# A change to a kernel

A Trainium2 kernel in raw Bass for eight cores. Each change is traced through the code before it is run; then its result is given, and at the end why.

## The inputs

From the reference program:

~~~python
D_MODEL = 2048
BATCH = 1
SEQ = 256
DEPTH = 1
GLA_HEADS = 4
GLA_DK = D_MODEL // 2
GLA_DV = D_MODEL
GLA_HK = GLA_DK // GLA_HEADS
GLA_HV = GLA_DV // GLA_HEADS
GLA_GATE_RANK = 16
GLA_TAU = 16.0
GLA_CHUNK = 64
NSA_HEADS = 16
NSA_KV_HEADS = 4
NSA_GROUP = NSA_HEADS // NSA_KV_HEADS
NSA_HD = D_MODEL // NSA_HEADS
CMP_STRIDE = 16
CMP_LEN = 2 * CMP_STRIDE
CMP_HIDDEN = 256
SLC_BLOCK = 64
SLC_TOPN = 16
WINDOW = 512
NSA_Q_BLOCK = 32
D_FF = ((8 * D_MODEL // 3 + 255) // 256) * 256
IN_SPLIT_SIZES = (GLA_DK, GLA_DK, GLA_DV, GLA_DV, GLA_GATE_RANK,
                  NSA_HEADS * NSA_HD, 6 * NSA_KV_HEADS * NSA_HD, 3 * NSA_HEADS,
                  2 * D_MODEL)
IN_WIDTH = sum(IN_SPLIT_SIZES)
NEG_INF = -1e30
RMS_EPS = 1e-6
kernel_name = 'hybrid_gla_nsa_block'
_drawn_inputs = setup_inputs
def setup_inputs(seed: int = 0) -> dict:
    key = jax.random.key(seed)
    ks = jax.random.split(key, 24)
    L = DEPTH
    f32 = jnp.float32
    def nrm(k, shape, fan_in):
        return jax.random.normal(k, shape, f32) * (fan_in ** -0.5)
    def gain(k, shape):
        return 1.0 + 0.02 * jax.random.normal(k, shape, f32)
    cin = CMP_LEN * NSA_HD
    return {
        'x': jax.random.normal(ks[0], (BATCH, SEQ, D_MODEL), f32),
        'g_mix': gain(ks[1], (L, D_MODEL)),
        'w_in': nrm(ks[2], (L, D_MODEL, IN_WIDTH), D_MODEL),
        'w_gla_gate': nrm(ks[3], (L, GLA_GATE_RANK, GLA_DK), GLA_GATE_RANK),
        'b_gla_gate': 0.1 * jax.random.normal(ks[4], (L, GLA_DK), f32),
        'g_gla_out': gain(ks[5], (L, GLA_HV)),
        'pe_cmp_k': 0.1 * jax.random.normal(ks[6], (L, CMP_LEN, NSA_HD), f32),
        'w_cmp_k1': nrm(ks[7], (L, cin, CMP_HIDDEN), cin),
        'w_cmp_k2': nrm(ks[8], (L, CMP_HIDDEN, NSA_HD), CMP_HIDDEN),
        'pe_cmp_v': 0.1 * jax.random.normal(ks[9], (L, CMP_LEN, NSA_HD), f32),
        'w_cmp_v1': nrm(ks[10], (L, cin, CMP_HIDDEN), cin),
        'w_cmp_v2': nrm(ks[11], (L, CMP_HIDDEN, NSA_HD), CMP_HIDDEN),
        'w_proj_gla': nrm(ks[12], (L, GLA_DV, D_MODEL), GLA_DV),
        'w_proj_nsa': nrm(ks[13], (L, NSA_HEADS * NSA_HD, D_MODEL), NSA_HEADS * NSA_HD),
        'w_out': nrm(ks[14], (L, D_MODEL, D_MODEL), D_MODEL),
        'g_ffn': gain(ks[15], (L, D_MODEL)),
        'w_ffn_gate': nrm(ks[16], (L, D_MODEL, D_FF), D_MODEL),
        'w_ffn_up': nrm(ks[17], (L, D_MODEL, D_FF), D_MODEL),
        'w_ffn_down': nrm(ks[18], (L, D_FF, D_MODEL), D_FF),
        'g_final': gain(ks[19], (D_MODEL,)),
    }
def setup_inputs(seed=0):
    import zlib
    import numpy as np
    out = dict(_drawn_inputs(seed))
    spreads = {}
    factors = {'g_mix': 3.653,
     'b_gla_gate': 3.927,
     'g_gla_out': 8.0,
     'pe_cmp_k': 23.838,
     'pe_cmp_v': 25.093,
     'g_ffn': 11.899,
     'g_final': 8.485}
    for name, (base, spread) in spreads.items():
        noise = np.random.default_rng([zlib.crc32(name.encode()), seed]).standard_normal(out[name].shape)
        drawn = base * np.exp(spread * noise) if base else spread * noise
        out[name] = jnp.asarray(drawn.astype(out[name].dtype))
    for name, factor in factors.items():
        out[name] = (out[name] * factor).astype(out[name].dtype)
    return out
~~~

## The kernel

This version passes the check below. Parts that the changes do not touch are left out, as marked.

~~~python
from contextlib import ExitStack
import numpy as np
import concourse.bass as bass
from concourse import mybir
F32 = mybir.dt.float32
F32R = mybir.dt.float32r
I32 = mybir.dt.int32
ALU = mybir.AluOpType
ACT = mybir.ActivationFunctionType
AX = mybir.AxisListType
CORES = 8
OWNERS = 4
P = 128
SEQ = 256
NT = SEQ // P
T = SEQ // OWNERS
D = 2048
KT = D // P
COL = 512
J = P // T
U = D // (J * COL)
# ... lines 22 to 24 left out
HK, HV = GLA_DK // GLA_HEADS, GLA_DV // GLA_HEADS
# ... lines 26 to 28 left out
HEADS, KV_HEADS, HD = 16, 4, 128
# ... lines 30 to 33 left out
HALF = 64
ITEMS = KV_HEADS * GROUP * T // P
PER_KV = ITEMS // KV_HEADS
# ... lines 37 to 48 left out
SB = 2048
SLOTS, MORE = 8, 6
FFN = 6
def unit_table():
    table = dict(gq=(J, COL, KT))
    for name in ("gr", "nq", "mga", "gv", "mgb", "pgla", "pnsa", "wout"):
        table |= {f"{name}{u}": (J, COL, KT) for u in range(U)}
    for n in range(FFN):
        width = min(COL, (D_FF - n * J * COL) // J)
        table |= {f"fg{n}": (J, width, KT), f"fu{n}": (J, width, KT)}
    return table | {f"down{u}": (J, COL, KT_FF) for u in range(U)}
UNITS = unit_table()
UNIT = {name: u for u, name in enumerate(UNITS)}
UNIT_BLOCKS = {name: g * w * k // SB for name, (g, w, k) in UNITS.items()}
OWN = [(name, b) for name in UNITS for b in range(UNIT_BLOCKS[name])]
# ... lines 64 to 66 left out
KV_BLOCKS = COL * KT // SB
STEPS = len(KV_STREAM) * KV_BLOCKS
OWN_LEAD, OWN_STEPS, OWN_NSA = 8, 88, 16
CMP_BLOCKS = 2 * CMP_LEN * CMP_HIDDEN // SB
CMP_FROM = 19
TP = {name: n for n, name in enumerate(
    ["sum_in", "h_own0", "h_own1", *(f"h{i}" for i in range(KT // 2)), "glr", "ngate", "gq", "g_gla", "gla",
     *(f"u{n}" for n in range(KT // 2)), "nq0", "nq1", "hidden", "og0", "og1", "hidden_T", "k_cmp", "v_cmp",
     *(f"p{i}{x}" for i in range(ITEMS) for x in "ab"), "merged0", "merged1", "x1_0", "x1_1", "sum_ffn",
     "g_fin0", "g_fin1", *(f"act{n}" for n in range(FFN)), "sum_out"])}
TP_READY = {name: n + 1 for n, name in enumerate(n for n in TP if n != "hidden")}
CONSTS = dict(ident=P, same_token=P, causal_bias=SEQ, cmp_bias=STRIDE, cmp_valid=STRIDE, gla_mask=NT * GLA_HEADS * T,
              own_slice=OWNERS, chunk_before=NCH, chunk_upto=NCH)
FIRST = CONSTS["ident"] + CONSTS["same_token"]
C_GMIX, C_GFFN, C_BG, C_PEK, C_PEV = 0, KT, 2 * KT, 2 * KT + GF, 2 * KT + GF + CMP_LEN
NPAR = C_PEV + CMP_LEN
def own_of_step(s):
    first, end = (OWN_LEAD + (OWN_STEPS - OWN_LEAD) * i // STEPS for i in (s, s + 1))
    return range(first, end)
def stream_order():
    order = [("own", o) for o in range(OWN_LEAD)]
    for s in range(STEPS):
        order += [("own", o) for o in own_of_step(s)] + [("kv", s)]
        if CMP_FROM <= s < CMP_FROM + CMP_BLOCKS:
            order.append(("cmp", s - CMP_FROM))
    return order + [("own", o) for o in range(OWN_STEPS, len(OWN))]
ORDER = stream_order()
PLACE = {entry: n for n, entry in enumerate(ORDER)}
LAST_BLOCK = {OWN[i][0] if kind == "own" else KV_STREAM[i // KV_BLOCKS] if kind == "kv" else "hidden": n
# ... lines 96 to 102 stand in the diff
    for n in range(SINGLES):
        freed[n % SLOTS // 2] = max(freed.get(n % SLOTS // 2, 0), n + 1)
    order, held, places = sorted(freed, key=lambda d: (freed[d], -d)), {d: 0 for d in freed}, []
    for m in range(PAIRS):
        d = order[m % DOUBLE_SLOTS]
        after = freed[d] if m < DOUBLE_SLOTS else SINGLES + 2 * (m - DOUBLE_SLOTS) + 2
        places.append((d, held[d], after))
# ... lines 110 to 119 stand in the diff
            return nc.alloc_sbuf_tensor_at(name, list(shape), dt, offset=offset)
        def region(size):
            r = base[0]
            base[0] += -(-size // 32) * 32
            return r
        def sb(name, *shape, dt=F32):
            return at(name, shape, region(4 * int(np.prod(shape[1:]))), dt)
        K = 1024
        const_first, const_rest = sb("const_first", P, FIRST), sb("const_rest", P, sum(CONSTS.values()) - FIRST)
        const, column = {}, 0
        for n, w in CONSTS.items():
            tensor, c = (const_first, column) if column < FIRST else (const_rest, column - FIRST)
            const[n] = tensor[:, c:c + w]
            column += w
        ident, same_token, causal_bias = const["ident"], const["same_token"], const["causal_bias"]
        cmp_bias, cmp_valid, gla_mask = const["cmp_bias"], const["cmp_valid"], const["gla_mask"]
        par = sb("par", P, NPAR)
        row_index = sb("row_index", P, 1, dt=I32)
        R_RING = region(SLOTS * 8 * K)
        ring = [at(f"ring{s}", (P, SB), R_RING + 8 * K * s) for s in range(SLOTS)]
# ... lines 140 to 142 left out
        w_hi, w_lo = ([at(f"{n}{i}", (P, SB // 2), R_W + 8 * K * m + 4 * K * i, F32R) for i in range(2)]
                      for m, n in enumerate(("w_hi", "w_lo")))
        double = [at(f"double{i}", (P, 2 * SB), r) for i, r in enumerate(
# ... lines 146 to 148 left out
        gains_sb = sb("gains_sb", U * J + 1, COL + (U + 1) * P)
# ... lines 150 to 152 left out
        rs = sb("rs", P, 8)
# ... lines 154 to 157 left out
        gla_r, gate_a, gate_b = (at(n, (P, U, COL), r) for n, r in
                                 (("gla_r", R_GLA_R), ("gate_a", R_GATE_A), ("gate_b", R_GATE_B)))
        lr_hi, lr_lo = (at(n, (P, KT, GATE_RANK), R_GLA_R + K * i, F32R) for i, n in enumerate(("lr_hi", "lr_lo")))
        x_in = at("x_in", (P, U, COL), R_GATE_A)
        r_gate = at("r_gate", (P, COL), R_GATE_A)
        staged = at("staged", (P, U, COL), R_GATE_B)
# ... lines 164 to 176 left out
        R_X, R_GK, R_B, R_LOG, R_KSW = (region(s * K) for s in (16, 8, 8, 8, 8))
# ... lines 178 to 180 left out
        own_junk = at("own_junk", (P, U * COL), R_B)
# ... lines 182 to 190 left out
        vsw = at("vsw", (P, 2, NT, COL), R_LOG)
# ... lines 192 to 203 left out
        merged = at("merged", (P, U, COL), R_GK + 12 * K)
        x_res = at("x_res", (P, U, COL), R_GLA_R)
        m_T = at("m_T", (P, KT, T), R_LOG)
        x1 = at("x1", (P, U, COL), R_LOG + 4 * K)
        f_T = at("f_T", (P, KT, T), R_KSW)
        y = at("y", (P, U, COL), R_KSW + 4 * K)
        g_fin = at("g_fin", (P, U, COL), R_X)
        ffn_gate = at("ffn_gate", (P, COL), R_X + 4 * K)
        act_st = at("act_st", (P, COL), R_X + 6 * K)
        late_junk = at("late_junk", (P, COL), R_X + 8 * K)
        banks = [ctx.enter_context(nc.psum_tensor(f"bank{n}", [P, COL], F32)) for n in range(8)]
        acc = banks[0:2]
        kv_bank = [banks[2:4], banks[4:6]]
        tp = banks[6:8]
        names = """const_landed rows_landed xres_landed pool_zeroed dve_zeroed par_landed x_landed0 x_landed1 xown_landed ws_landed gate_landed
            masks_landed gains_landed w2_landed out_stored
            hid_zeroed attn_zeroed keep_ones keep_ready block_done acc_stored0 acc_stored1
            kv_done kv_stored0 kv_stored1 tp_ready tp_stored0 tp_stored1 dve_step act_step
            hi_ready lo_ready kv_half_done h_hi_ready lr_hi_ready lr_lo_ready sumsq_in ms_ready root_ready rs_ready
# ... lines 223 to 231 stand in the diff
        def wait_tp(eng, name):
            eng.wait_ge(S["tp_ready"], TP_READY[name])
        def tp_stored(name):
            return S[f"tp_stored{TP[name] % 2}"], TP[name] // 2 + 1
        def kv_stored(name):
            return S[f"kv_stored{KV[name] % 2}"], 2 * (KV[name] // 2 + 1)
        def acc_of(name):
            return acc[UNIT[name] % 2]
        def acc_stored(name):
            return S[f"acc_stored{UNIT[name] % 2}"], UNIT[name] // 2 + 1
        def wait_unit(eng, name):
            eng.wait_ge(S["block_done"], LAST_BLOCK[name] + 1)
        def wait_kv(eng, name):
            eng.wait_ge(S["block_done"], LAST_BLOCK[name] + 1)
        def f32(ap):
            return ap.bitcast(F32)
        def by_tile(t, u=0, f=4):
            return t[:, 4 * J * u:4 * J * u + f * J, :].rearrange("p (j f) t -> p f j t", f=f)
        def tiles4(bank, f=4):
            return bank[:, 0:f * P].rearrange("p (f j t) -> p f j t", f=f, j=J)
        def gains(column, first=0, count=KT):
            return par[:, column + first:column + first + count]
        def gains_by_tile(column, u):
            g = gains(column, 4 * J * u, 4 * J).rearrange("p (j f a) -> p f j a", f=4, a=1)
            return g.broadcast_to([P, 4, J, T])
        @block.sync
        def _(sp):
            sp.dma_start(row_index[:, :], rows).then_inc(S["rows_landed"], 16)
            sp.dma_start(x_in[:, :, :], x_own).then_inc(S["xown_landed"], 16)
            sp.dma_start(const_first[:, :], consts[:, 0:FIRST]).then_inc(S["const_landed"], 16)
            for t in range(NT):
                sp.dma_start(h_tok[:, t, :], x_all[t]).then_inc(S[f"x_landed{t}"], 16)
            sp.dma_start(par[:, :], params).then_inc(S["par_landed"], 16)
            sp.dma_start(ws[:, :, :], wsmall).then_inc(S["ws_landed"], 16)
            sp.dma_start(w_gate_sb[:, :], w_gate).then_inc(S["gate_landed"], 16)
            sp.dma_start(const_rest[:, :], consts[:, FIRST:]).then_inc(S["masks_landed"], 16)
            sp.dma_start(gains_sb[:, :], out_gains).then_inc(S["gains_landed"], 16)
            sp.dma_start(w2_sb[:, :, :, :], w2).then_inc(S["w2_landed"], 16)
# ... lines 270 to 276 stand in the diff
        def _(pool):
            for s in range(SLOTS // 2):
                nc.gpsimd.memset(ring[s][:, :], 0.0).then_inc(S["pool_zeroed"], 1)
            stream_rows = wstream.rearrange("n p c -> (n p) c")
            def gather(n):
                if n < SLOTS // 2:
                    pool.wait_ge(S["pool_zeroed"], n + 1)
                elif n < SLOTS:
                    pool.wait_ge(S["dve_zeroed"], n - SLOTS // 2 + 1)
                else:
                    pool.wait_ge(S["block_done"], n - SLOTS + 1)
                nc.gpsimd.indirect_dma_start(
                    ring[n % SLOTS][:, :], None, stream_rows, bass.IndirectOffsetOnAxis(ap=row_index[:, 0:1], axis=0),
                    element_offset=n * P * SB, bounds_check=P - 1, oob_is_err=False).then_inc(S[f"landed{n % SLOTS}"], 16)
            pool.wait_ge(S["rows_landed"], 16)
            for n in range(SLOTS):
                gather(n)
            nc.gpsimd.memset(hid[:, :], 0.0).then_inc(S["hid_zeroed"], 1)
            nc.gpsimd.memset(attn[:, :, :], 0.0).then_inc(S["attn_zeroed"], 1)
            nc.gpsimd.memset(chunk_keep[:, :], 1.0).then_inc(S["keep_ones"], 1)
            pool.wait_ge(S["keep_ones"], 1)
            nc.gpsimd.memset(chunk_keep[:, :].rearrange("p (n c) -> p n c", c=CHUNK)[:, :, 0:1], 0.0).then_inc(
                S["keep_ready"], 1)
            for n in range(SLOTS, SINGLES):
                gather(n)
            pair_rows = wpairs.rearrange("n p c -> (n p) c")
            for m, (d, _, after) in enumerate(PAIR_PLACES):
                pool.wait_ge(S["block_done"], after)
                nc.gpsimd.indirect_dma_start(
# ... lines 306 to 311 stand in the diff
            def next_block():
                n = used[0]
                used[0] += 1
# ... lines 315 to 322 stand in the diff
                n = TP[name]
                if n >= 2:
                    pe.wait_ge(S[f"tp_stored{n % 2}"], n // 2)
                return tp[n % 2]
            def take_kv(name):
                n = KV[name]
                if n >= 2:
                    pe.wait_ge(S[f"kv_stored{n % 2}"], 2 * (n // 2))
                return kv_bank[n % 2]
            def transpose_rows(name, st, f=4):
                bank = take_tp(name)
                for i in range(f):
                    end = nc.tensor.transpose(bank[:, i * P:(i + 1) * P], st[:, i * P:(i + 1) * P], ident[:, :])
                end.then_inc(S["tp_ready"], 1)
            def sum_over_groups(name, *columns):
                bank = take_tp(name)
                for column in columns:
                    end = nc.tensor.matmul(bank[:, 0:1], same_token[:, :], sumsq[:, column:column + 1],
                                           start=column == columns[0], stop=column == columns[-1])
                end.then_inc(S["tp_ready"], 1)
            def stationary(name, k, j):
# ... lines 344 to 355 left out
                if kind == "down":
                    return act_T[:, k, :]
                return h_own_T[:, k, :]
            needs = {("gq", 0): [tp_stored("h_own0"), tp_stored("h_own1")],
                     ("gv0", 0): [tp_stored(f"u{KT // 2 - 2}"), tp_stored(f"u{KT // 2 - 1}")],
                     ("pgla0", 0): [tp_stored("og0"), tp_stored("og1")],
                     ("pnsa0", 0): [kv_stored(f"nsa{ITEMS - 2}"), kv_stored(f"nsa{ITEMS - 1}")],
                     ("wout0", 0): [tp_stored("merged0")], ("wout0", 4): [tp_stored("merged1")],
                     ("fg0", 0): [tp_stored("x1_0")], ("fg0", 4): [tp_stored("x1_1")],
                     ("down0", 0): [tp_stored(f"act{FFN - 3}"), tp_stored(f"act{FFN - 2}")],
                     ("down0", 20): [tp_stored(f"act{FFN - 1}")]}
            def own_block(o):
                name, b = OWN[o]
                groups, width, k_tiles = UNITS[name]
                if b == 0 and UNIT[name] >= 2:
                    pe.wait_ge(acc_stored(name)[0], UNIT[name] // 2)
                for need in needs.get((name, b), ()):
                    pe.wait_ge(*need)
                down = name[:-1] == "down"
                if down and b == 0:
                    nc.tensor.matmul(acc_of(name)[:, :], ident[:, :], x1[:, int(name[-1]), :], start=True, stop=False)
                w = next_block()
# ... lines 378 to 383 stand in the diff
                end.then_inc(S["block_done"], 1)
            def wait_h_all():
                for i in (KT // 2 - 2, KT // 2 - 1):
                    pe.wait_ge(*tp_stored(f"h{i}"))
            def kv_block(s):
                name, b = KV_STREAM[s // KV_BLOCKS], s % KV_BLOCKS
                pair = take_kv(name) if b == 0 else kv_bank[KV[name] % 2]
                next_block()
                for half in range(2):
                    pe.wait_ge(S["lo_ready"], 2 * s + half + 1)
                    for i in range(2):
                        k = 4 * b + 2 * half + i
                        if name in ("vs", "vw"):
                            for t in range(NT):
                                rows, cols = slice(t * P, (t + 1) * P), slice(i * COL, (i + 1) * COL)
                                for m, (h, w) in enumerate(((h_hi, w_hi), (h_hi, w_lo), (h_lo, w_hi))):
                                    end = nc.tensor.matmul(pair[t][:, :], h[:, k, rows], w[half][:, cols],
                                                           start=k == 0 and m == 0, stop=k == KT - 1 and m == 2)
                        else:
                            for f in range(4):
                                o = pair[f // 2][:, f % 2 * SEQ:(f % 2 + 1) * SEQ]
                                cols = slice(i * COL + f * P, i * COL + (f + 1) * P)
                                for m, (w, h) in enumerate(((w_hi, h_hi), (w_hi, h_lo), (w_lo, h_hi))):
                                    end = nc.tensor.matmul(o, w[half][:, cols], h[:, k, :],
                                                           start=k == 0 and f % 2 == 0 and m == 0,
                                                           stop=k == KT - 1 and f % 2 == 1 and m == 2)
                    end.then_inc(S["block_done" if half else "kv_half_done"], 1)
            def cmp_block(c):
# ... lines 412 to 423 left out
                end.then_inc(S["block_done"], 1)
# ... lines 425 to 454 left out
            def take_gains(name, n):
                rows_of = gains_sb[:, COL + n * P:COL + (n + 1) * P]
                nc.tensor.matmul(take_tp(name)[:, :], rows_of, gains_sb[:, 0:COL], start=True,
# ... lines 458 to 505 left out
            def nsa_scores(i):
                g, half = divmod(i, PER_KV)
# ... lines 508 to 513 left out
                q = q_T[:, g, half * J:(half + 1) * J, :].rearrange("p u t -> p (u t)")
# ... lines 515 to 585 left out
            def own_unit(name, hooks={}):
                for b in range(UNIT_BLOCKS[name]):
                    own_block(OWN.index((name, b)))
# ... lines 589 to 595 left out
            def merged_transposed(u):
                def go():
                    pe.wait_ge(S["merged_ready"], u + 1)
# ... lines 599 to 605 left out
            def ffn_sum():
                pe.wait_ge(S["sumsq_ffn"], U)
                sum_over_groups("sum_ffn", 5, 6)
            def last_gains():
                for u in range(U):
                    take_gains(f"g_fin{u}", 1 + u)
# ... lines 612 to 620 left out
            own_unit("down0", {2: act_transposed(FFN - 1)})
            own_unit("down1")
            pe.wait_ge(S["sumsq_out"], U)
            sum_over_groups("sum_out", 7, 8)
        @block.scalar
        def _(act):
# ... lines 627 to 631 left out
            def root(columns):
                nc.scalar.activation(rs[:, columns], ms[:, columns], ACT.Sqrt).then_inc(S["root_ready"], 1)
            def store_kv(name, dest):
                wait_kv(act, name)
                nc.scalar.activation(dest, kv_bank[KV[name] % 2][0][:, :], ACT.Copy).then_inc(
                    kv_stored(name)[0], 1)
            def sigmoid_unit(name, dest):
                wait_unit(act, name)
                return nc.scalar.activation(dest, acc_of(name)[:, :], ACT.Sigmoid)
# ... lines 641 to 652 left out
            act.wait_ge(S["rs_ready"], 1)
            nc.scalar.activation(h_tok[:, 1, :], h_tok[:, 1, :], ACT.Copy, scale=rs[:, 1:2]).then_inc(
                S["h_tok_ready"], 1)
            act.wait_ge(S["par_landed"], 16)
            for i in range(KT // 2):
                name = f"h{i}"
                wait_tp(act, name)
                for kk in range(2):
                    k = 2 * i + kk
                    end = nc.scalar.activation(h_hi[:, k, :], tp_bank(name)[:, kk * SEQ:(kk + 1) * SEQ], ACT.Copy,
                                               scale=par[:, C_GMIX + k:C_GMIX + k + 1])
                end.then_inc(S["h_hi_ready"], 1)
                if i == 0:
                    act.wait_ge(S["ws_landed"], 16)
                    nc.scalar.activation(lr_hi[:, :, :], ws[:, :, 0:GATE_RANK], ACT.Copy).then_inc(S["lr_hi_ready"], 1)
            def split(s):
                n = PLACE["kv", s]
                act.wait_ge(S[f"landed{n % SLOTS}"], 16 * (n // SLOTS + 1))
                for half in range(2):
                    if s:
                        if half:
                            act.wait_ge(S["block_done"], PLACE["kv", s - 1] + 1)
                        else:
                            act.wait_ge(S["kv_half_done"], s)
                    part = ring[n % SLOTS][:, half * SB // 2:(half + 1) * SB // 2]
                    nc.scalar.activation(w_hi[half][:, :], part, ACT.Copy).then_inc(S["hi_ready"], 1)
# ... lines 679 to 687 left out
            def gla_queries():
                wait_unit(act, "gq")
                act.wait_ge(*tp_stored("h_own0"))
                nc.scalar.activation(staged[:, 0, :], acc_of("gq")[:, :], ACT.Copy).then_inc(acc_stored("gq")[0], 1)
            def last_gain(u):
                wait_tp(act, f"g_fin{u}")
                nc.scalar.activation(g_fin[:, u, :], tp_bank(f"g_fin{u}")[:, :], ACT.Copy).then_inc(
                    tp_stored(f"g_fin{u}")[0], 1)
            def own_decays():
                act.wait_ge(S["b_ready"], 1)
                nc.scalar.activation(q_dec[:, :, :], q_dec[:, :, :], ACT.Exp, scale=1.0 / TAU).then_inc(S["own_exp"], 1)
            def key_decays():
                act.wait_ge(S["b_ready"], 2)
                nc.scalar.activation(log_a[:, :], log_a[:, :], ACT.Exp, scale=1.0 / TAU).then_inc(S["factor_ready"], 1)
# ... lines 702 to 706 left out
            def nsa_queries(u):
                wait_unit(act, f"nq{u}")
                wait_tp(act, "gq")
                nc.scalar.activation(staged[:, u, :], acc_of(f"nq{u}")[:, :], ACT.Copy).then_inc(
                    acc_stored(f"nq{u}")[0], 1)
            def gla_squares(u):
                wait_unit(act, f"gv{u}")
                wait_tp(act, f"nq{u}")
                nc.scalar.activation(staged[:, u, :], acc_of(f"gv{u}")[:, :], ACT.Square,
# ... lines 716 to 724 left out
            def hidden_gates():
                act.wait_ge(S["block_done"], LAST_BLOCK["hidden"] + 1)
                for n in range(2):
                    rows = slice(n * HALF, n * HALF + NC4)
                    nc.scalar.activation(hid_gate[rows, :], tp_bank("hidden")[rows, 0:CMP_HIDDEN],
                                         ACT.Sigmoid).then_inc(S["hid_gate_ready"], 1)
            def hidden_transposed():
                wait_tp(act, "hidden_T")
                nc.scalar.activation(hid_T[:, :, :].rearrange("p k n -> p (k n)"), tp_bank("hidden_T")[:, 0:2 * P],
                                     ACT.Copy).then_inc(tp_stored("hidden_T")[0], 1)
            def compressed_keys():
                wait_tp(act, "k_cmp")
                nc.scalar.activation(k_cmp_T[:, :], tp_bank("k_cmp")[:, 0:NC4], ACT.Copy).then_inc(
                    tp_stored("k_cmp")[0], 1)
            for s in range(STEPS):
                split(s)
# ... lines 741 to 789 left out
            def nsa_store(i):
                g, half = divmod(i, PER_KV)
                wait_tp(act, f"p{i}a")
                nc.scalar.activation(p_T[i % 2][:, :, :, :].rearrange("p n t q -> p (n t q)"), tp_bank(f"p{i}a")[:, :],
                                     ACT.Copy).then_inc(tp_stored(f"p{i}a")[0], 1)
                act.wait_ge(S["pv_done"], i + 1)
                nc.scalar.activation(on_T[:, g, half * P:(half + 1) * P], kv_bank[KV[f"nsa{i}"] % 2][1][:, P:2 * P],
                                     ACT.Copy).then_inc(kv_stored(f"nsa{i}")[0], 1)
# ... lines 798 to 802 left out
            for u in range(U):
                act.wait_ge(*acc_stored(f"wout{u}"))
                nc.scalar.activation(late_junk[:, :], x1[:, u, :], ACT.Square,
                                     accum_out=sumsq[:, 5 + u:6 + u]).then_inc(S["sumsq_ffn"], 1)
                act.wait_ge(S["sumsq_ffn"], u + 1)
            act.wait_ge(*tp_stored("sum_ffn"))
            root(slice(5, 6))
            for u in range(U):
                last_gain(u)
            act.wait_ge(S["rs_ready"], 4)
            for n in range(FFN):
                width = UNITS[f"fg{n}"][1]
                wait_unit(act, f"fg{n}")
                if n:
                    act.wait_ge(*acc_stored(f"fu{n - 1}"))
                nc.scalar.activation(ffn_gate[:, 0:width], acc_of(f"fg{n}")[:, 0:width], ACT.Sigmoid,
                                     scale=rs[:, 5:6]).then_inc(S["sigmoid_ready"], 1)
            nc.scalar.activation(root_junk[:, :], ms[:, 5:6], ACT.Sqrt)
            for u in range(U):
                wait_unit(act, f"down{u}")
                nc.scalar.activation(late_junk[:, :], acc_of(f"down{u}")[:, :], ACT.Square,
                                     accum_out=sumsq[:, 7 + u:8 + u]).then_inc(S["sumsq_out"], 1)
# ... lines 825 to 830 stand in the diff
            def step(ins):
                ins.then_inc(S["dve_step"], 1)
                steps[0] += 1
                dve.wait_ge(S["dve_step"], steps[0])
            def settle(ins, sem, value):
                ins.then_inc(sem, 1)
                dve.wait_ge(sem, value)
            roots = [0]
            def reciprocal_root(c):
                roots[0] += 1
                dve.wait_ge(S["root_ready"], roots[0])
                step(nc.vector.reciprocal(rs[:, c], rs[:, c]))
                step(nc.vector.tensor_tensor(rs_t[:, c], rs[:, c], rs[:, c], ALU.mult))
                step(nc.vector.scalar_tensor_tensor(rs_t[:, c], rs_t[:, c], -0.5, ms[:, c], ALU.mult, ALU.mult))
                settle(nc.vector.scalar_tensor_tensor(rs[:, c], rs_t[:, c], 1.5, rs[:, c], ALU.add, ALU.mult),
                       S["rs_ready"], roots[0])
            def mean(c, total, n):
                return nc.vector.tensor_scalar(ms[:, c], total, 1.0 / n, EPS, ALU.mult, ALU.add)
            def store_kv(name, dest):
                wait_kv(dve, name)
                nc.vector.tensor_copy(dest, kv_bank[KV[name] % 2][1][:, :]).then_inc(kv_stored(name)[0], 1)
            def store_T(name, t, u, column=None, f=4):
# ... lines 853 to 856 left out
                else:
                    ins = nc.vector.tensor_tensor(dest, src, gains_by_tile(column, u), ALU.mult)
# ... lines 859 to 868 left out
            ins = nc.vector.tensor_scalar(staged[:, :, :], x_in[:, :, :], rs[:, 2:3], None, ALU.mult)
            ins.then_inc(S["h_own_staged"], 1)
            nc.vector.tensor_scalar(h_tok[:, 0, :], h_tok[:, 0, :], rs[:, 0:1], None, ALU.mult).then_inc(
# ... lines 872 to 875 left out
            for i in range(KT // 2):
                name = f"h{i}"
                dve.wait_ge(S["h_hi_ready"], i + 1)
                for kk in range(2):
                    k = 2 * i + kk
                    ins = nc.vector.scalar_tensor_tensor(h_lo[:, k, :], tp_bank(name)[:, kk * SEQ:(kk + 1) * SEQ],
                                                         par[:, C_GMIX + k:C_GMIX + k + 1], f32(h_hi[:, k, :]),
                                                         ALU.mult, ALU.subtract)
# ... lines 884 to 890 left out
            def split(s):
                n = PLACE["kv", s]
                for half in range(2):
                    dve.wait_ge(S["hi_ready"], 2 * s + half + 1)
                    part = ring[n % SLOTS][:, half * SB // 2:(half + 1) * SB // 2]
                    nc.vector.tensor_tensor(w_lo[half][:, :], part, f32(w_hi[half][:, :]), ALU.subtract).then_inc(
                        S["lo_ready"], 1)
# ... lines 898 to 900 left out
            def decay_gates():
# ... lines 902 to 911 left out
                nc.vector.scalar_tensor_tensor(log_a[:, :], b_all[:, :], -1.0, b_all[:, :], ALU.mult,
                                               ALU.min).then_inc(S["nega_ready"], 1)
            def log_decays():
# ... lines 915 to 917 left out
                for f in range(GF):
                    part = slice(f * SEQ, (f + 1) * SEQ)
                    ins = nc.vector.tensor_tensor_scan(b_all[:, part], chunk_keep[:, :], log_a[:, part], 0.0, ALU.mult,
                                                       ALU.add)
                step(ins)
            def own_decays():
                own = const["own_slice"]
                dve.wait_ge(S["masks_landed"], 16)
                step(nc.vector.tensor_scalar(q_dec[:, :, :], b3[:, :, 0:T], own[:, 0:1], None, ALU.mult))
                for i in range(1, OWNERS):
                    ins = nc.vector.scalar_tensor_tensor(q_dec[:, :, :], b3[:, :, i * T:(i + 1) * T], own[:, i:i + 1],
                                                         q_dec[:, :, :], ALU.mult, ALU.add)
# ... lines 930 to 932 left out
            def key_decays():
                before = const["chunk_before"][:, :].rearrange("p (a n) -> p a n", a=1).broadcast_to([P, GF, NCH])
                step(nc.vector.tensor_tensor(chunk_off[:, :, :], b4[:, :, :, CHUNK - 1:CHUNK].rearrange(
                    "p f n a -> p f (n a)"), before, ALU.mult))
# ... lines 937 to 939 left out
                for m in range(NCH):
                    off = chunk_off[:, :, m:m + 1].broadcast_to([P, GF, CHUNK])
                    step(nc.vector.tensor_scalar(log4[:, :, m, :], b4[:, :, m, :], const["chunk_upto"][:, m:m + 1],
                                                 None, ALU.mult))
                    ins = nc.vector.tensor_tensor(log4[:, :, m, :], off, log4[:, :, m, :], ALU.subtract)
                ins.then_inc(S["b_ready"], 1)
            def gla_queries():
# ... lines 947 to 949 left out
                for f in range(4):
                    ins = nc.vector.scalar_tensor_tensor(q4[:, f, :, :], src[:, f, :, :], float(HK) ** -0.5,
                                                         q4[:, f, :, :], ALU.mult, ALU.mult)
                ins.then_inc(tp_stored("gq")[0], 1)
            def gla_keys():
# ... lines 955 to 957 left out
                nc.vector.tensor_tensor(flat4(gk_T[:, :, :]), flat4(gk_T[:, :, :]), log_a[:, :], ALU.mult).then_inc(
                    S["k_dec_ready"], 1)
            def gla_gate(u):
                dve.wait_ge(S["r_gate_ready"], u + 1)
                nc.vector.tensor_tensor(gla_r[:, u, :], acc_of(f"gr{u}")[:, :], r_gate[:, :], ALU.mult).then_inc(
                    acc_stored(f"gr{u}")[0], 1)
            def head_gains():
# ... lines 965 to 967 left out
                g = tp_bank("g_gla")[:, :].rearrange("p (a c) -> p a c", a=1).broadcast_to([P, U, COL])
                settle(nc.vector.tensor_tensor(gla_r[:, :, :], gla_r[:, :, :], g, ALU.mult), *tp_stored("g_gla"))
# ... lines 970 to 974 left out
            def gla_mixed(n):
                wait_tp(dve, f"u{n}")
                g = gains(C_GMIX, 2 * n, 2).rearrange("p (k a) -> p k a", a=1).broadcast_to([P, 2, GLA_HEADS * T])
                nc.vector.tensor_tensor(u_T[:, 2 * n:2 * n + 2, :],
                                        tp_bank(f"u{n}")[:, :].rearrange("p (k q) -> p k q", k=2), g,
                                        ALU.mult).then_inc(tp_stored(f"u{n}")[0], 1)
            def nsa_queries(u):
                wait_tp(dve, f"nq{u}")
                dest = q_T[:, J * u:J * (u + 1), :, :].rearrange("p g f t -> p f g t")
                nc.vector.tensor_scalar(dest, tiles4(tp_bank(f"nq{u}")), float(HD) ** -0.5, None,
                                        ALU.mult).then_inc(tp_stored(f"nq{u}")[0], 1)
            def flatten(n):
                name, col = (("kc", C_PEK), ("vc", C_PEV))[n]
                dve.wait_ge(*kv_stored(name))
                for half in range(2):
                    tokens = kvc_T[:, n, :, half * STRIDE:half * STRIDE + NCMP * STRIDE]
                    src = tokens.rearrange("p h (j l) -> p l h j", l=STRIDE)
                    pos = gains(col, half * STRIDE, STRIDE).rearrange("p (l a b) -> p l a b", a=1, b=1).broadcast_to(
                        [P, STRIDE, KV_HEADS, NCMP])
                    nc.vector.tensor_tensor(flat[n][:, half * STRIDE:(half + 1) * STRIDE, :, :], src, pos,
                                            ALU.add).then_inc(S["flat_ready"], 1)
            def gla_outputs(u):
# ... lines 997 to 1000 left out
                nc.vector.scalar_tensor_tensor(staged[:, u, :], acc_of(f"gv{u}")[:, :], rs[:, c], gla_r[:, u, :],
                                               ALU.mult, ALU.mult).then_inc(acc_stored(f"gv{u}")[0], 1)
            def hidden():
                dve.wait_ge(S["hid_gate_ready"], 2)
                dve.wait_ge(S["hid_zeroed"], 1)
                for n in range(2):
                    rows = slice(n * HALF, n * HALF + NC4)
                    ins = nc.vector.tensor_tensor(hid[rows, :], tp_bank("hidden")[rows, 0:CMP_HIDDEN],
                                                  hid_gate[rows, :], ALU.mult)
# ... lines 1010 to 1014 left out
            for s in range(STEPS):
                split(s)
# ... lines 1017 to 1076 left out
            def nsa_weights(i):
                b, (g, half) = i % 2, divmod(i, PER_KV)
                dve.wait_ge(S["p_exp"], i + 1)
                step(nc.vector.reciprocal(coef[:, b, :], coef[:, b, :]))
                step(nc.vector.tensor_tensor(coef[:, b, :], coef[:, b, :], branch_gate[:, half, :, g], ALU.mult))
                nc.vector.scalar_tensor_tensor(p_c[b][:, 0:NCMP], p_c[b][:, 0:NCMP], coef[:, b, 0:1],
                                               cmp_valid[:, 0:NCMP], ALU.mult, ALU.mult)
                by = coef[:, b, 1:3].rearrange("p (n a) -> p n a", a=1).broadcast_to([P, 2, SEQ])
                nc.vector.tensor_tensor(p_sc[b][:, :, :], p_sc[b][:, :, :], by, ALU.mult).then_inc(S["p_ready"], 1)
# ... lines 1086 to 1089 left out
            def gate_gla(u):
                wait_unit(dve, f"pgla{u}")
                dve.wait_ge(*acc_stored(f"mga{u}"))
                nc.vector.tensor_tensor(merged[:, u, :], acc_of(f"pgla{u}")[:, :], gate_a[:, u, :], ALU.mult).then_inc(
# ... lines 1094 to 1104 left out
            for u in range(U):
                wait_unit(dve, f"pnsa{u}")
                dve.wait_ge(*acc_stored(f"mgb{u}"))
                settle(nc.vector.tensor_tensor(gate_b[:, u, :], acc_of(f"pnsa{u}")[:, :], gate_b[:, u, :], ALU.mult),
                       *acc_stored(f"pnsa{u}"))
                nc.vector.tensor_tensor(merged[:, u, :], merged[:, u, :], gate_b[:, u, :], ALU.add).then_inc(
                    S["merged_ready"], 1)
                store_T(f"merged{u}", m_T, u)
            dve.wait_ge(S["xres_landed"], 16)
            for u in range(U):
                wait_unit(dve, f"wout{u}")
                nc.vector.tensor_tensor(x1[:, u, :], acc_of(f"wout{u}")[:, :], x_res[:, u, :], ALU.add).then_inc(
                    acc_stored(f"wout{u}")[0], 1)
                store_T(f"x1_{u}", f_T, u, C_GFFN)
            wait_tp(dve, "sum_ffn")
            mean(slice(5, 6), tp_bank("sum_ffn")[:, 0:1], D).then_inc(tp_stored("sum_ffn")[0], 1)
            reciprocal_root(slice(5, 6))
            for n in range(FFN):
                width = UNITS[f"fg{n}"][1]
                cols = slice(0, width)
                dve.wait_ge(S["sigmoid_ready"], n + 1)
                nc.vector.scalar_tensor_tensor(ffn_gate[:, cols], acc_of(f"fg{n}")[:, cols], rs[:, 5:6],
                                               ffn_gate[:, cols], ALU.mult, ALU.mult).then_inc(
                                                   acc_stored(f"fg{n}")[0], 1)
                if n:
                    store_T(f"act{n - 1}", act_T, n - 1)
                wait_unit(dve, f"fu{n}")
                dve.wait_ge(*acc_stored(f"fg{n}"))
                nc.vector.scalar_tensor_tensor(act_st[:, cols], acc_of(f"fu{n}")[:, cols], rs[:, 5:6],
# ... lines 1134 to 1146 stand in the diff
def blocks_of(w):
    return row_tiles(w).reshape(P, -1, SB).transpose(1, 0, 2)
def rows_by_group(v):
    return v.reshape(T, U, J, COL).transpose(2, 0, 1, 3).reshape(P, U * COL)
def core_constants(owner):
    token = owner * T + np.arange(P) % T
    chunk = owner * T // CHUNK
    heads_token = np.tile(owner * T + np.arange(T), GLA_HEADS)
    s = np.arange(SEQ)
    ends = np.arange(STRIDE) * STRIDE + CMP_LEN - 1
    seen = ends[None, :] <= token[:, None]
    parts = dict(
        ident=np.eye(P),
        same_token=np.arange(P)[:, None] % T == np.arange(P)[None, :] % T,
        causal_bias=np.where(s[None, :] <= token[:, None], 0.0, NEG),
        cmp_bias=np.where(seen, 0.0, NEG),
        cmp_valid=seen,
        gla_mask=(s.reshape(NT, P).T[:, :, None] <= heads_token[None, None, :]).reshape(P, NT * GLA_HEADS * T),
# ... lines 1165 to 1168 left out
    return np.concatenate([parts[n].astype(np.float32) for n in CONSTS], axis=1)
def kernel(x, g_mix, w_in, w_gla_gate, b_gla_gate, g_gla_out, pe_cmp_k, w_cmp_k1, w_cmp_k2, pe_cmp_v, w_cmp_v1,
# ... lines 1171 to 1175 left out
    wide = dict(gr=w_in[:, O_GR:O_LR], nq=w_in[:, O_NQ:O_KV], mga=w_in[:, O_MG:O_MG + D], gv=w_in[:, O_GV:O_GR],
                mgb=w_in[:, O_MG + D:], pgla=np.asarray(w_proj_gla)[0], pnsa=np.asarray(w_proj_nsa)[0],
                wout=np.asarray(w_out)[0], down=np.asarray(w_ffn_down)[0])
    units = dict(gq=w_in[:, O_GQ:O_GK])
    for name, w in wide.items():
        units |= {f"{name}{u}": w[:, u * J * COL:(u + 1) * J * COL] for u in range(U)}
    for n in range(FFN):
        part = slice(n * J * COL, min((n + 1) * J * COL, D_FF))
        units[f"fg{n}"], units[f"fu{n}"] = f_gate[:, part], f_up[:, part]
    own = np.concatenate([blocks_of(units[name]) for name in UNITS])
    kv = np.concatenate([blocks_of(w_in[:, O_GK:O_GV][:, n * COL:(n + 1) * COL]) for n in range(2)]
                        + [blocks_of(w_in[:, O_KV + n * COL:O_KV + (n + 1) * COL]) for n in (0, 1, 2, 4, 3, 5)])
    hidden = np.stack([row_tiles(np.asarray(w)[0]).reshape(P, CMP_BLOCKS, SB // 2) for w in (w_cmp_k1, w_cmp_v1)])
    cmp = hidden.transpose(2, 1, 0, 3).reshape(CMP_BLOCKS, P, SB)
    blocks = dict(own=own, kv=kv, cmp=cmp)
    stream = np.stack([blocks[kind][n] for kind, n in ORDER])
    def by_feature(v):
        return np.asarray(v).reshape(-1, P).T
    params = np.concatenate([by_feature(g_mix), by_feature(g_ffn), by_feature(b_gla_gate),
                             np.asarray(pe_cmp_k)[0].T, np.asarray(pe_cmp_v)[0].T], axis=1)
    gates = w_in[:, O_NG:O_MG].reshape(D, 3, KV_HEADS, PER_KV, J).transpose(0, 4, 3, 1, 2).reshape(D, -1)
    small = np.concatenate([w_in[:, O_LR:O_NQ], gates], axis=1)
    w2 = np.stack([np.asarray(w)[0].reshape(2, P, HD) for w in (w_cmp_k2, w_cmp_v2)])
    x = np.asarray(x).reshape(SEQ, D)
    out_gains = np.concatenate([np.asarray(g_final).reshape(U * J, COL), np.asarray(g_gla_out).reshape(1, HV)])
    takes = np.zeros((U * J + 1, 1 + U, P), np.float32)
    takes[U * J, 0] = 1.0
    for u in range(U):
        takes[u * J:(u + 1) * J, 1 + u] = np.repeat(np.eye(J), T, axis=1)
# ... lines 1205 to 1211 stand in the diff
        "w2": w2.transpose(2, 0, 1, 3),
        "out_gains": out_gains,
    }
    shared = {n: np.ascontiguousarray(a) for n, a in shared.items()}
    every = np.arange(P, dtype=np.int32).reshape(P, 1)
    cores = []
    for c in range(CORES):
        owner, works = c // (CORES // OWNERS), c % (CORES // OWNERS) == 1
        mine = dict(x_all=x.reshape(NT, P, D), x_own=rows_by_group(x[owner * T:(owner + 1) * T]), rows=every)
        if not works:
            mine = dict(x_all=np.zeros((NT, P, D), np.float32), x_own=np.zeros((P, U * COL), np.float32), rows=every + P)
        mine = {n: np.ascontiguousarray(a) for n, a in mine.items()}
        cores.append(dict(shared, **mine, consts=np.ascontiguousarray(core_constants(owner))))
    nc = bacc.Bacc("TRN2", target_bir_lowering=False, num_devices=CORES)
    args = {n: nc.dram_tensor(n, a.shape, I32 if n == "rows" else F32, kind="ExternalInput").ap()
            for n, a in cores[0].items()}
    out = nc.dram_tensor("out", (P, U * COL), F32, kind="ExternalOutput").ap()
    build(nc, out=out, **args)
    r = run_bass_kernel_spmd(nc, cores, core_ids=list(range(CORES)))
    rows = [r.results[c]["out"].reshape(J, T, U, COL).transpose(1, 2, 0, 3).reshape(T, D)
            for c in range(1, CORES, CORES // OWNERS)]
    return np.concatenate(rows).reshape(1, SEQ, D)
~~~

## The check

Each version is built for the chip and then run in the instruction-level simulator with its race detector on. The run must end, and the outputs must be finite and agree with the reference within bounds. A version can fail by a data race, a semaphore race, a deadlock, NaN or inf, wrong values, a read of memory that it has not written, or a refusal by the build. The simulator fills memory that was never written with NaN and refuses most reads of bytes that still belong to an earlier tile. The race detector takes semaphore waits and drains, with what follows from them, as order. Queue order serves between TensorE's matmuls and transposes, except in the row-tile case below; on another engine it does not order a compute instruction's write after an earlier compute instruction's read, whatever the distance. It also counts as data races, when nothing orders them, two engines on one PSUM bank and 32-partition quadrant, reads included; two matmuls from different row tiles of one tiling mode into one bank and quadrant; and two Pool instructions in which different Q7 cores both read or both write the same 16 partitions, the cores being counted from each operand's start partition. A wait on an engine's compute instruction covers its earlier compute instructions. Most reads of SBUF or PSUM bytes last written under another tensor's name are refused, padding included.

## Change 1, to the kernel above

~~~diff
--- before.py
+++ after.py
@@ -96,7 +96,8 @@
               for n, (kind, i) in enumerate(ORDER)}
 LAST_KV = PLACE["kv", STEPS - 1]
 SINGLES = LAST_KV + SLOTS + (len(ORDER) - LAST_KV - SLOTS) % 2
-PAIRS = (len(ORDER) - SINGLES) // 2
+PAIRS = (len(ORDER) - SINGLES) // 2 - 1
+PIECES = SB // COL
 DOUBLE_SLOTS = (SLOTS + MORE) // 2
 def place_pairs():
     freed = {SLOTS // 2 + i: LAST_KV + 1 for i in range(MORE // 2)}
@@ -110,10 +111,11 @@
         held[d] += 1
     return places
 PAIR_PLACES = place_pairs()
+LAST_SLOT = PAIR_PLACES[PAIRS - DOUBLE_SLOTS][0]
 def after_unit(name):
     last = OWN.index((name, UNIT_BLOCKS[name] - 1))
     return next(s for s in range(STEPS) if last < own_of_step(s).stop) + 1
-def build(nc, wstream, wpairs, x_all, x_own, rows, consts, params, wsmall, w_gate, w2, out_gains, out):
+def build(nc, wstream, wpairs, wsingle, wpieces, x_all, x_own, rows, consts, params, wsmall, w_gate, w2, out_gains, out):
     with ExitStack() as ctx:
         base = [16512]
         def at(name, shape, offset, dt=F32):
@@ -223,9 +225,10 @@
             h_tok_ready h_own_staged
             nega_ready ln_ready b_ready factor_ready own_exp k_dec_ready r_gate_ready
             flat_ready hid_gate_ready sumsq_gla nmax_ready p_exp p_ready pv_done
-            merged_ready sumsq_ffn sigmoid_ready sumsq_out y_ready""".split()
+            merged_ready sumsq_ffn sigmoid_ready sumsq_out y_gained y_ready0 y_ready1 single_landed""".split()
         S = {n: ctx.enter_context(nc.semaphore(n)) for n in names + [f"landed{s}" for s in range(SLOTS)] + [
-            f"pair_landed{d}" for d in range(DOUBLE_SLOTS)]}
+            f"pair_landed{d}" for d in range(DOUBLE_SLOTS)] + [
+            f"piece_landed{i}" for i in range(PIECES)]}
         block = ctx.enter_context(nc.Block())
         def tp_bank(name):
             return tp[TP[name] % 2]
@@ -270,7 +273,7 @@
             sp.wait_ge(*acc_stored(f"gv{U - 1}"))
             sp.dma_start(x_res[:, :, :], x_own).then_inc(S["xres_landed"], 16)
             for u in range(U):
-                sp.wait_ge(S["y_ready"], u + 1)
+                sp.wait_ge(S[f"y_ready{u}"], 1)
                 sp.dma_start(out[:, u * COL:(u + 1) * COL], y[:, u, :]).then_inc(S["out_stored"], 16)
             sp.wait_ge(S["out_stored"], 16 * U)
         @block.gpsimd
@@ -306,6 +309,16 @@
                     double[d][:, :], None, pair_rows, bass.IndirectOffsetOnAxis(ap=row_index[:, 0:1], axis=0),
                     element_offset=m * P * 2 * SB, bounds_check=P - 1, oob_is_err=False).then_inc(
                         S[f"pair_landed{d}"], 16)
+            pool.wait_ge(S["block_done"], SINGLES + 2 * (PAIRS - DOUBLE_SLOTS) + 2)
+            nc.gpsimd.indirect_dma_start(
+                double[LAST_SLOT][:, 0:SB], None, wsingle, bass.IndirectOffsetOnAxis(ap=row_index[:, 0:1], axis=0),
+                element_offset=0, bounds_check=P - 1, oob_is_err=False).then_inc(S["single_landed"], 16)
+            piece_rows = wpieces.rearrange("n p c -> (n p) c")
+            for i in range(PIECES):
+                nc.gpsimd.indirect_dma_start(
+                    double[LAST_SLOT][:, SB + i * COL:SB + (i + 1) * COL], None, piece_rows,
+                    bass.IndirectOffsetOnAxis(ap=row_index[:, 0:1], axis=0), element_offset=i * P * COL,
+                    bounds_check=P - 1, oob_is_err=False).then_inc(S[f"piece_landed{i}"], 16)
         @block.tensor
         def _(pe):
             used = [0]
@@ -315,8 +328,12 @@
                 if n < SINGLES:
                     pe.wait_ge(S[f"landed{n % SLOTS}"], 16 * (n // SLOTS + 1))
                     return ring[n % SLOTS][:, :]
+                half = (n - SINGLES) % 2
+                if n >= len(ORDER) - 2:
+                    if half == 0:
+                        pe.wait_ge(S["single_landed"], 16)
+                    return double[LAST_SLOT][:, half * SB:(half + 1) * SB]
                 d, held, _ = PAIR_PLACES[(n - SINGLES) // 2]
-                half = (n - SINGLES) % 2
                 pe.wait_ge(S[f"pair_landed{d}"], 16 * (held + 1))
                 return double[d][:, half * SB:(half + 1) * SB]
             def take_tp(name):
@@ -378,6 +395,8 @@
                 chunks = SB // width
                 for i in range(chunks):
                     k, j = divmod(b * chunks + i, groups)
+                    if o == len(OWN) - 1:
+                        pe.wait_ge(S[f"piece_landed{i}"], 16)
                     end = nc.tensor.matmul(acc_of(name)[j * T:(j + 1) * T, 0:width], stationary(name, k, j),
                                            w[:, i * width:(i + 1) * width], start=k == 0 and not down,
                                            stop=k == k_tiles - 1)
@@ -825,6 +844,9 @@
                 act.wait_ge(S["sumsq_out"], u + 1)
             act.wait_ge(*tp_stored("sum_out"))
             root(slice(6, 7))
+            act.wait_ge(S["y_gained"], 1)
+            act.wait_ge(S["rs_ready"], 5)
+            nc.scalar.activation(y[:, 0, :], y[:, 0, :], ACT.Copy, scale=rs[:, 6:7]).then_inc(S["y_ready0"], 1)
         @block.vector
         def _(dve):
             steps = [0]
@@ -1134,13 +1156,14 @@
                                                ffn_gate[:, cols], ALU.mult, ALU.mult).then_inc(
                                                    acc_stored(f"fu{n}")[0], 1)
             store_T(f"act{FFN - 1}", act_T, FFN - 1, f=UNITS[f"fu{FFN - 1}"][1] // P)
+            dve.wait_ge(*tp_stored("g_fin1"))
+            wait_unit(dve, "down0")
+            nc.vector.tensor_tensor(y[:, 0, :], acc_of("down0")[:, :], g_fin[:, 0, :], ALU.mult).then_inc(S["y_gained"], 1)
             wait_tp(dve, "sum_out")
             mean(slice(6, 7), tp_bank("sum_out")[:, 0:1], D).then_inc(tp_stored("sum_out")[0], 1)
             reciprocal_root(slice(6, 7))
-            for u in range(U):
-                dve.wait_ge(*tp_stored(f"g_fin{u}"))
-                nc.vector.scalar_tensor_tensor(y[:, u, :], acc_of(f"down{u}")[:, :], rs[:, 6:7], g_fin[:, u, :],
-                                               ALU.mult, ALU.mult).then_inc(S["y_ready"], 1)
+            nc.vector.scalar_tensor_tensor(y[:, 1, :], acc_of("down1")[:, :], rs[:, 6:7], g_fin[:, 1, :], ALU.mult,
+                                           ALU.mult).then_inc(S["y_ready1"], 1)
 def row_tiles(w):
     k, n = w.shape
     return w.reshape(k // P, P, n).transpose(1, 0, 2).reshape(P, -1)
@@ -1205,7 +1228,9 @@
     out_gains = np.concatenate([out_gains, takes.reshape(U * J + 1, -1)], axis=1)
     shared = {
         "wstream": stream[:SINGLES],
-        "wpairs": stream[SINGLES:].reshape(PAIRS, 2, P, SB).transpose(0, 2, 1, 3).reshape(PAIRS, P, 2 * SB),
+        "wsingle": stream[-2],
+        "wpieces": stream[-1].reshape(P, PIECES, COL).transpose(1, 0, 2),
+        "wpairs": stream[SINGLES:-2].reshape(PAIRS, 2, P, SB).transpose(0, 2, 1, 3).reshape(PAIRS, P, 2 * SB),
         "params": params,
         "wsmall": small.reshape(KT, P, NSMALL).transpose(1, 0, 2),
         "w_gate": np.asarray(w_gla_gate)[0],
~~~

### Trace

**Step 1. Inventory, in the diff's order.**
- `PAIRS` drops by one; `PIECES = SB // COL` is 4.
- `LAST_SLOT` names the double slot for the last two blocks; `build` takes `wsingle` and `wpieces`.
- Semaphores: `y_ready` goes; `y_gained`, `y_ready0`, `y_ready1`, `single_landed` and `piece_landed0..3` come.
- SP: each store waits on its own `y_ready{u}`.
- Pool: one gather of 2048 columns, then four of 512, all into `double[LAST_SLOT]`.
- PE: `next_block` treats the last two blocks apart; the last own block waits per piece.
- ACT: scales `y[:, 0, :]` in place at the end.
- DVE: multiplies the `down0` bank by `g_fin` early, into `y[:, 0, :]`; `y[:, 1, :]` is made as before.
- Host: `wsingle`, `wpieces` and a shorter `wpairs`.

**Step 2. Block counts.** Own blocks: `gq` has 2*512*16/2048 = 8. The eight wide names give 8*2*8 = 128. `fg`/`fu` give 5*8 + 4 = 44 each, so 88. D_FF is 5632, so `KT_FF` is 44 and `down` gives 22*2 = 44. The sum is 268. The kv stream has 8 names of 4 blocks, 32 in all, and cmp adds 8. `ORDER` has 308 entries. Entries up to the last kv are 88 + 32 + 8 = 128, so `LAST_KV` = 127. `SINGLES` = 135 + 173 % 2 = 136. New `PAIRS` = 172/2 - 1 = 85, and `stream[136:-2]` holds 170 blocks, which is 85 pairs. The reshape fits.

**Step 3. Which slot do the last blocks take, and is it free?** The old pair 85 would take `order[85 % 7]` = `order[1]`. `PAIR_PLACES[78]` takes `order[78 % 7]` = `order[1]`, the same slot. Pair 78 holds blocks 292 and 293, done when `block_done` reaches 294. The pool waits for 136 + 2*78 + 2 = 294. The slot is free when the five gathers start, and they write disjoint columns: 0:2048, then 2048:2560 up to 3584:4096.

**Step 4. PE on the last blocks.** Block 305 is the second half of pair 84 and takes the old path. Block 306 has half 0 and waits `single_landed` 16. Block 307 has half 1 and waits nothing in `next_block`. It is own block 267, `o == len(OWN) - 1`, width 512, so `chunks` = 4, and chunk i waits `piece_landed{i}` before reading columns i*512 of the second half. Each semaphore has one DMA raising it by 16, so no other increment can meet its wait. No cycle appears: the gathers need only block_done 294, which PE reaches through pairs already gathered.

**Step 5. Host layout.** `stream[-1]` is (128, 2048); reshaped to (128, 4, 512) and transposed, it is piece, partition, column. Row i*128+p of `piece_rows` begins at element i*P*COL + p*512, which matches `element_offset=i * P * COL`. `wsingle` is `stream[-2]`, (128, 2048), offset 0. On the idle cores the indices are 128 and up, dropped by the bound exactly as for the pairs. The values agree with what the undivided pair carried.

**Step 6. `g_fin` before its read.** ACT writes `g_fin[:, 0, :]` then `g_fin[:, 1, :]`. DVE waits `tp_stored("g_fin1")` only. A wait on an ACT instruction covers its earlier ones, so column 0 is ordered too.

**Step 7. The early read of the `down0` bank.** `UNIT` for `down0` and `down1` differ by one, so they use different `acc` banks; PE filling `down1` does not touch the `down0` bank. Who else touches that bank while DVE reads it? ACT has, printed:
`wait_unit(act, f"down{u}")`
`nc.scalar.activation(late_junk[:, :], acc_of(f"down{u}")[:, :], ACT.Square, ...).then_inc(S["sumsq_out"], 1)`.
For u = 0 this reads the whole `down0` bank, 128 partitions, as soon as down0's last block is done.
DVE now has:
`dve.wait_ge(*tp_stored("g_fin1"))`, `wait_unit(dve, "down0")`, then the `tensor_tensor` reading `acc_of("down0")[:, :]`.
Both engines are released by the same `block_done` value. Does any wait order one after the other? ACT's completion is marked by `sumsq_out` reaching 1. DVE does not wait on it here. `g_fin1` was stored by ACT before the FFN loop, so it covers nothing of the Square. In the other direction ACT waits `y_gained` only after both Squares and the root. The preceding DVE work, `store_T(f"act{FFN - 1}", ...)`, precedes PE's `down0` block 20 and so precedes the Square; it orders nothing after it.

**Step 8. Was this ordered before?** The removed loop read both banks after `wait_tp(dve, "sum_out")`. PE raised that after `pe.wait_ge(S["sumsq_out"], U)`, hence after both Squares. The early multiply stands ahead of `wait_tp(dve, "sum_out")`, so that chain no longer covers it. The Trainium skill's page "PSUM — Partial Sum Buffer" states that ScalarE and VectorE reading one bank and quadrant at once collide, read against read included, and that the colliding reads return wrong data. The check counts such a pair as a race. All four quadrants are shared. This is followed to a failure.

**Step 9. `y[:, 1, :]` and `down1`.** DVE reads the `down1` bank after `sum_out`, which follows ACT's second Square. That pair is ordered.

**Step 10. `y[:, 0, :]` between engines.** ACT waits `y_gained` 1, then `rs_ready` 5. The FFN section waited `rs_ready` 4, and the `sum_out` root is the next one, so 5 is its value. The in-place Copy writes SBUF after DVE's write, and SP waits `y_ready0`. Ordered, and an ACT scale from `[P, 1]` is legal. The product differs only in rounding order.

**Step 11. Earlier write of `y`.** `y` lies at `R_KSW + 4K`, 4 KiB; `f_T` takes the first 4 KiB and `x1`, still needed by `down1`, lies in `R_LOG`. The places of `act_T` and of some doubles are left out, so an overlap with the now earlier write cannot be read off.

**Step 12. Weighing.** The streaming half holds: slot, threshold, pieces and layout all check out. The certain fault is the unordered ACT Square and DVE multiply on the `down0` PSUM bank; no printed wait separates them on any schedule. Arithmetic and waits otherwise lead to finite values and an end. The forecast is a data race reported as a PSUM bank conflict.

Verdict before the run: it fails with a data race (chance of passing: 4 in 100).

### Result

The version failed with a data race.

~~~text
PsumBankConflict: PSUM bank conflict (core 0): Activation READ(bank1) and the earlier DVE READ(bank1) both use PSUM bank 1, partitions 0-31, and nothing orders them: the earlier instruction is DVE instruction #286 and engine Activation is only synchronized with DVE instructions through #285.
Prior Instruction I-5421 : DVE TensorTensor wait:S[block_done]>=286 out=[dt.float32@y_134_set:[[1024, 128], [1, 512]]] in=[dt.float32@bank1_set:[[512, 128], [1, 512]], dt.float32@g_fin_135_set:[[1024, 128], [1, 512]]] op=AluOpType.mult  update:S[y_gained]++1
Current Instruction I-4866 : ACT Activation wait:S[block_done]>=286 out=[dt.float32@late_junk_138_set:[[512, 128], [1, 512]], dt.float32@sumsq_78_set+7:[[16, 128], [1, 1]]] in=[dt.float32@bank1_set:[[512, 128], [1, 512]], 0, 1, 0] func=ActivationFunctionType.Square  update:S[sumsq_out]++1
~~~

## Trying a fix

Step 7 found this fault. DVE instruction #286, I-5421, is the `y_gained` multiply; I-4866 is the first `Square`. Both read `bank1`, the `down0` bank, after `block_done` 286. DVE must wait for `sumsq_out` 1, which keeps the multiply ahead of `sum_out`.

~~~diff
--- before.py
+++ after.py
@@ -1159,4 +1159,5 @@
             dve.wait_ge(*tp_stored("g_fin1"))
             wait_unit(dve, "down0")
+            dve.wait_ge(S["sumsq_out"], 1)
             nc.vector.tensor_tensor(y[:, 0, :], acc_of("down0")[:, :], g_fin[:, 0, :], ALU.mult).then_inc(S["y_gained"], 1)
             wait_tp(dve, "sum_out")
~~~

The wait orders the multiply after the first `Square`. The second increment of `sumsq_out` follows ACT's own wait for the first, so it races with nothing. ACT needs `y_gained` only after both squares, so no cycle forms. The remaining risk is the early write of `y[:, 0, :]`: its bytes could overlap `act_T` or a double slot, whose places are left out. A pass is likely. Chance of passing: 84 in 100.

The patched version passed the check.

The patched version passed, so the run confirms the added order and shows no second fault, though it was not run on a chip. The patch cures the fault. "DVE must wait" is too strong: an ACT wait on `y_gained` before its first `Square` would also order the pair. `wait_unit(dve, "down0")` is now redundant, since that Square waited for the same unit. Only the overlap of the two bank reads is given up. The forecast's overlap risk rested on left-out lines.

## Why change 1 failed

The deciding rule is that ScalarE and VectorE may not use one PSUM bank and quadrant unordered, even when both only read. It is in the check and in the Trainium skill's PSUM page. Before the change, `wait_tp(dve, "sum_out")` protected the read, because PE raises it behind both Squares. That page measured two overlapping readers raising `PSUM_COLLISION` and mostly getting wrong data, so a chip would be harmed whenever the reads overlap, likely as one count releases both (not run).

The trace in hindsight. The forecast was right. Step 7 decided it by setting the two bank readers side by side and testing the waits in both directions; step 8 named the lost chain through `sum_out`. Step 11 rested on left-out lines, the places of `act_T` and of some doubles. The patched version still has no wait that holds the write of `y[:, 0, :]` until `down1` is finished, and the check reported no fault in that placement. Its pass also supports steps 3 to 6 and 10 on the gathers, the pieces, `g_fin` and the in-place scaling.

To carry over. When a PSUM read is moved ahead of a wait, list the other engines that read the same bank and quadrant as well as its writer, and check that a remaining wait orders each one; a shared wait on the matmul does not order the two readers.
